# A change to a kernel

A Trainium2 kernel in Tile. Each change is traced through the code before it is run; then its result is given, and at the end why.

## The inputs

From the reference program:

~~~python
D_MODEL = 1024
BATCH = 1
SEQ = 1024
DEPTH = 1
DEC_BATCH = 1
DEC_SEQ = 1024
PAST_LEN = 128
HEAD_DIM = 64
N_HEADS = 8
N_KV = 2
GROUP = N_HEADS // N_KV
ATT_WIDTH = N_HEADS * HEAD_DIM
KV_WIDTH = N_KV * HEAD_DIM
GM_HEADS = 8
GM_HD = 64
GM_WIDTH = GM_HEADS * GM_HD
MIX_WIDTH = ATT_WIDTH + GM_WIDTH
IN_WIDTH = ATT_WIDTH + 2 * KV_WIDTH + 2 * GM_WIDTH
BLK = 128
WINDOW = 128
CHUNK = 128
N_BUCKETS = 32
MAX_DIST = 128
D_FF = int(math.ceil(8 * D_MODEL / 3 / 256) * 256)
EPS = 1e-6
NEG = -1e30
kernel_name = "hymba_style_window_gqa_gmlp_encoder"
_drawn_inputs = setup_inputs
def setup_inputs(seed: int = 0) -> dict:
    key = jax.random.key(seed)
    ks = jax.random.split(key, 20)
    f = jnp.float32
    nrm = lambda k, shape, s: jax.random.normal(k, shape, f) * s
    L = DEPTH
    return {
        "x_prompt": nrm(ks[0], (BATCH, SEQ, D_MODEL), 1.0),
        "x_sample": nrm(ks[1], (DEC_BATCH, DEC_SEQ, D_MODEL), 1.0),
        "rel_bias_table": nrm(ks[2], (N_BUCKETS, N_HEADS), 0.5),
        "norm1": 1.0 + nrm(ks[3], (L, D_MODEL), 0.05),
        "w_in": nrm(ks[4], (L, D_MODEL, IN_WIDTH), D_MODEL ** -0.5),
        "q_gain": 1.0 + nrm(ks[5], (L, HEAD_DIM), 0.05),
        "k_gain": 1.0 + nrm(ks[6], (L, HEAD_DIM), 0.05),
        "sink": nrm(ks[7], (L, N_HEADS), 0.5),
        "v_gain": 1.0 + nrm(ks[8], (L, GM_WIDTH), 0.05),
        "w_s": nrm(ks[9], (L, GM_HEADS, CHUNK, CHUNK), CHUNK ** -0.5),
        "b_s": 1.0 + nrm(ks[10], (L, GM_HEADS, CHUNK), 0.1),
        "attn_out_gain": 1.0 + nrm(ks[11], (L, ATT_WIDTH), 0.05),
        "gmlp_out_gain": 1.0 + nrm(ks[12], (L, GM_WIDTH), 0.05),
        "w_o": nrm(ks[13], (L, MIX_WIDTH, D_MODEL), MIX_WIDTH ** -0.5),
        "norm2": 1.0 + nrm(ks[14], (L, D_MODEL), 0.05),
        "w_gate": nrm(ks[15], (L, D_MODEL, D_FF), D_MODEL ** -0.5),
        "w_up": nrm(ks[16], (L, D_MODEL, D_FF), D_MODEL ** -0.5),
        "w_down": nrm(ks[17], (L, D_FF, D_MODEL), D_FF ** -0.5),
    }
def setup_inputs(seed=0):
    import zlib
    import numpy as np
    out = dict(_drawn_inputs(seed))
    spreads = {}
    factors = {'sink': 64.0, 'v_gain': 3.129, 'b_s': 3.565}
    for name, (base, spread) in spreads.items():
        noise = np.random.default_rng([zlib.crc32(name.encode()), seed]).standard_normal(out[name].shape)
        drawn = base * np.exp(spread * noise) if base else spread * noise
        out[name] = __import__('jax').numpy.asarray(drawn.astype(out[name].dtype))
    for name, factor in factors.items():
        out[name] = (out[name] * factor).astype(out[name].dtype)
    return out
~~~

## The kernel

This version passes the check below. Parts that the changes do not touch are left out, as marked.

~~~python
import math
from contextlib import ExitStack
import concourse.bass as bass
import concourse.tile as tile
from concourse import mybir
from concourse.masks import make_identity
from concourse._compat import with_exitstack
F32 = mybir.dt.float32
F32R = mybir.dt.float32r
F16 = mybir.dt.float16
AF = mybir.ActivationFunctionType
ALU = mybir.AluOpType
AX = mybir.AxisListType
P = 128
D = 1024
KD = D // P
NT = 16
TS = 8
NH = 8
NKV = 2
HD = 64
AW = 512
GW = 512
# ... lines 24 to 28 left out
GROUP = 4
# ... lines 30 to 44 left out
def plan_order(steps):
    seen = {}
    keys = []
    for n, (fn, _) in enumerate(steps):
        i = seen[fn.__name__] = seen.get(fn.__name__, -1) + 1
        keys.append((WHEN[fn.__name__][i] if WHEN else 0, n))
    return [n for _, n in sorted(keys)]
@with_exitstack
def kernel_body(
    ctx: ExitStack,
    tc: tile.TileContext,
    xn: bass.AP,
    xT: bass.AP,
    w_in: bass.AP,
    w_o: bass.AP,
    wg: bass.AP,
    wu: bass.AP,
    wd: bass.AP,
# ... lines 63 to 68 stand in the diff
):
    nc = tc.nc
    cp = ctx.enter_context(tc.tile_pool(name="cp", bufs=1))
    sm = ctx.enter_context(tc.tile_pool(name="sm", bufs=4))
    big = ctx.enter_context(tc.tile_pool(name="big", bufs=4))
    k4p = ctx.enter_context(tc.tile_pool(name="k4p", bufs=1))
# ... lines 75 to 81 stand in the diff
        return big.tile(list(shape), dt, tag="h16", name=name)
    def small(name, w, bufs=2, dt=F32):
        return sm.tile([P, w], dt, tag=f"s_{name}", name=name, bufs=bufs)
    def mm(name, shape):
        return psm.tile(list(shape), F32, tag="mm", name=name)
    def xx(name, shape):
        return psx.tile(list(shape), F32, tag="xx", name=name)
    def split_gain16(hi, lo, src, gain):
        nc.scalar.mul(hi, src, gain)
        nc.vector.scalar_tensor_tensor(lo, src, gain, hi, ALU.mult, ALU.subtract)
    load = nc.sync.dma_start
    store = nc.sync.dma_start
    ident = cp.tile([P, P], F32, name="ident")
    make_identity(nc, ident)
    nhalf = cp.tile([P, 16], F32, name="nhalf")
    nc.gpsimd.memset(nhalf, -0.5)
    pm = cp.tile([P, 2], F32, name="pm")
    nc.gpsimd.memset(pm[:, 0:1], -0.5)
    nc.gpsimd.memset(pm[:, 1:2], 0.5)
    onec = cp.tile([P, P], F32, name="onec")
    nc.gpsimd.memset(onec, 1.0)
    cst = cp.tile([P, 3 * KD + 2 * NH + 2], F32, name="cst")
    nc.sync.dma_start(cst, consts)
# ... lines 105 to 111 stand in the diff
    nc.vector.tensor_scalar(gsign, gprod, 0.0, -2.0, ALU.is_ge, ALU.mult)
    nc.vector.tensor_scalar_add(gsign, gsign, 1.0)
    nc.vector.tensor_mul(gprod, gprod, gsign)
    nc.vector.tensor_scalar_mul(gprod, gprod, -1.0 / math.sqrt(HD))
# ... lines 116 to 118 left out
    skc = cp.tile([P, NH], F32, name="skc")
    nc.vector.tensor_scalar(skc, sks, -1.0, SINK_CLAMP, ALU.mult, ALU.add)
    def rsqrt_mean(name, ms, w, eps, up=1.0):
        t = small(name + "_e", w)
        if up == 1.0:
            nc.vector.tensor_scalar_add(t, ms, eps)
        else:
            nc.vector.tensor_scalar(t, ms, eps, up**-2, ALU.add, ALU.mult)
        r = small(name + "_r", w)
        nc.gpsimd.tensor_tensor(r, t, nhalf[:, :w], ALU.pow)
        return r
    mix_a = [dr.tile([P, AW], F32, name=f"mix_a{t}") for t in range(NT)]
    xh_d = [dr.tile([P, 2, KD, P], F16, name=f"xh_d{t}") for t in range(NT)]
    gv_d = [dr.tile([P, GW], F32, name=f"gv_d{t}") for t in range(NT)]
# ... lines 133 to 139 stand in the diff
    rstd1 = [rstd_all[:, t : t + 1] for t in range(NT)]
    w_in_v = w_in.rearrange("(k p) c -> p k c", p=P)
    steps = []
    wq16 = h16("wq16", (P, 2, KD, 512), F16)
    misc = h16("misc", (P, 4096), F32)
    kv16 = misc[:, 0:2048].bitcast(F16).rearrange("p (z k c) -> p z k c", z=2, k=KD)
    ws16 = misc[:, 2048:3072].bitcast(F16).rearrange("p (z h c) -> p z h c", z=2, h=NH)
# ... lines 147 to 157 left out
    T = {}
# ... lines 159 to 161 left out
    def lazy(key, make):
        if key not in T:
            T[key] = make()
        return T[key]
    def tabs_rows():
        tabs = T["tabs"] = cp.tile([NKV * 16 + 1, NH], F32, name="tabs")
# ... lines 168 to 180 left out
    def warm_fill():
        T["warm"] = k4("S", "warm", (P, 512), F16)
        nc.vector.memset(T["warm"], 0.0)
    def warm_mm():
        ps = xx("ps_warm", [P, 512])
        for _ in range(8):
            nc.tensor.matmul(ps, T["warm"][:, 0:P], T["warm"], start=True, stop=True)
    def x0_load(k):
        xs = lazy(("xs0", k // 2), lambda: k4("XL", f"xs_s{k}", (P, 2, GROUP, P)))
        load(xs[:, k % 2], xT[0:GROUP, :, k, :].rearrange("t p j -> p t j"))
    def x0_hi(k):
        hi = lazy(("xh0", k // 2), lambda: k4("M", f"xh_s{k}", (P, 2, GROUP, P), F32R))
        nc.scalar.copy(hi[:, k % 2], T["xs0", k // 2][:, k % 2])
    def x0_lo(k):
        lo = lazy(("xl0", k // 2), lambda: k4("L", f"xl_s{k}", (P, 2, GROUP, P), F32R))
        hi = T["xh0", k // 2][:, k % 2]
        nc.vector.tensor_sub(lo[:, k % 2], T["xs0", k // 2][:, k % 2], hi.bitcast(F32))
    def wq_load(k):
        raw = lazy(("wqr", k // 2), lambda: k4("L", f"wqr{k}", (P, 2, AW)))
        load(raw[:, k % 2], w_in_v[:, k, 0:AW])
    def wq_raw(k):
        return T["wqr", k // 2][:, k % 2]
    def wq_hi(k):
        wt = T["wqt", k] = k4("S", f"wqt{k}", (P, 2, AW), F32R)
        nc.scalar.mul(wt[:, 0], wq_raw(k), g1s[:, k : k + 1])
# ... lines 206 to 301 left out
    def x16_mm(ps, x, w, ks):
        for k in ks:
            xh, xl = x[:, 0, k, :], x[:, 1, k, :]
# ... lines 305 to 349 left out
    def qkv_hi(k, kv):
        dst, src = (kv16, wkv_raw(k)) if kv else (wq16, wq_raw(k))
        nc.scalar.mul(dst[:, 0, k], src, g_of(S_QKV, k))
    def qkv_lo(k, kv):
        dst, src = (kv16, wkv_raw(k)) if kv else (wq16, wq_raw(k))
# ... lines 355 to 366 left out
    def g_load(z, n):
        src = w_in_v[:, 2 * n : 2 * n + 2, gc0[z] : gc0[z] + GW]
# ... lines 369 to 371 left out
        else:
            dst = g_block(z)[:, 2 * n + 2 : 2 * n + 4].rearrange("p k z c -> p k (z c)").bitcast(F32)
# ... lines 374 to 412 left out
    kT, vS, qT, live = {}, {}, {}, {}
# ... lines 414 to 422 left out
    def kv_mm(t, j):
# ... lines 424 to 429 left out
        for k in ks:
            xh, xl = x0(k, t)
# ... lines 432 to 437 left out
    def q_out(t):
        pq = pq0[t] if t < GROUP else T["pq", t]
        qk = qk_tile(t)
        dst = qk[:, 0:AW].rearrange("p (j v d) -> p v j d", v=NKV, d=HD)
        src = pq.rearrange("p (v j d) -> p v j d", v=NKV, d=HD)
# ... lines 443 to 469 left out
    def qk_sum(t):
        ss = T["ss", t] = small("qk_ss", 10)
# ... lines 472 to 483 left out
        nc.tensor.transpose(T["pk", t], T["qk", t][:, AW:640], ident)
# ... lines 485 to 487 left out
            nc.tensor.transpose(T["pt", t][:, j, :], T["qk", t][:, j * P : (j + 1) * P], ident)
# ... lines 489 to 497 left out
        nc.vector.scalar_tensor_tensor(k[:, 1, ks], T["pk", t], kg, k[:, 0, ks], ALU.mult, ALU.subtract)
# ... lines 499 to 506 left out
    def score_mm(t, hp):
        s = t // TS
        lo_b, nb, _ = band(t)
        W = nb * P
# ... lines 511 to 518 left out
    def score_out(t, hp, v):
        _, nb, off = band(t)
# ... lines 521 to 553 left out
    def p_hi(t, hp):
        W = band(t)[1] * P
        ph = T["ph", t, hp] = k4("M", f"ph{t}_{hp}", (P, 2, 2, W), F16)
        nc.scalar.copy(ph[:, 0], T["sc", t, hp][:, :, :W])
    def p_lo(t, hp):
        W = band(t)[1] * P
        ph = T["ph", t, hp]
        nc.vector.tensor_sub(ph[:, 1], T["sc", t, hp][:, :, :W], ph[:, 0])
    def p_turn(t, hp):
        W = band(t)[1] * P
        pT = T["pT", t, hp] = k4("L" if hp in (0, 3) else "M", f"pT{t}_{hp}", (P, 2, 2, W), F16)
        dst = pT.rearrange("p c j (b q) -> p (c j b) q", q=P)
        load(dst, T["ph", t, hp].rearrange("p c j w -> p (c j w)"), transpose=True)
    def pv_mm(t, hp, v):
        if ("po", t) not in T:
            T["po", t] = mm(f"po{t}", [P, NH, HD])
        lo_b, nb, _ = band(t)
# ... lines 571 to 689 left out
    def wo_gain_mm():
        T["psw"] = xx("ps_w", [P, KD])
        nc.tensor.matmul(T["psw"], onec, wss, start=True, stop=True)
    def wo_gain_add():
        tot = T["wtot"] = small("m", 1)
        nc.vector.tensor_reduce(tot, T["psw"], AX.X, ALU.add)
        nc.vector.tensor_scalar_add(tot, tot, 1e-37)
    def wo_gain_pow():
        r = T["wr"] = small("den", 1)
# ... lines 699 to 705 left out
    def wo_tiles(i):
        if i not in wo:
            wo[i] = [k4("M" if i < 4 else "L", f"wo{i}{c}", (P, 4, 512), F16) for c in "hl"]
        return wo[i]
    def wo_load(k, j):
        r = T["wraw", k, j] = k4("XN", f"wr{k + 4 * j}", (P, 2, 512))
        load(r, w_o[(k + 4 * j) * P : (k + 4 * j + 1) * P, :].rearrange("p (z d) -> p z d", z=2))
    def wo_mul(k, j):
        r = T["wraw", k, j]
        nc.scalar.mul(r, r, wgain[:, k + 4 * j : k + 4 * j + 1])
    def wo_block(k, i):
        return T["wraw", k, i // 2][:, i % 2]
    def wo_hi(k, i, b):
        nc.scalar.copy(wo_tiles(i)[0][:, k, :], wo_block(k, b))
# ... lines 720 to 722 left out
    def wo_sub(k, dst, a, b):
        nc.vector.tensor_sub(wo_block(k, dst), wo_block(k, a), wo_block(k, b))
    def wo6_load(z):
        st = T["wo6", z] = k4("XN", f"wq_{z}", (P, 2, 512))
        r0 = (4 + 2 * z) * P
        load(st, w_o[r0 : r0 + 2 * P, 512:D].rearrange("(k p) d -> p k d", p=P))
    def wo6_hi(k):
        nc.scalar.mul(wo_tiles(6)[0][:, k, :], T["wo6", k // 2][:, k % 2], wgain[:, 4 + k : 5 + k])
    def wo6_lo(k):
        w = wo_tiles(6)
        nc.vector.scalar_tensor_tensor(
            w[1][:, k, :], T["wo6", k // 2][:, k % 2], wgain[:, 4 + k : 5 + k], w[0][:, k, :], ALU.mult, ALU.subtract
        )
    EARLY = [(0, 0), (0, 1), (1, 0), (1, 1)]
    kss = cp.tile([P, 8], F32, name="kss")
    winvs, wsc = {}, {}
    n2r = cp.tile([P, 2], F32, name="n2_r")
    def norm_pair(name, total, mul, width=1):
        e = cp.tile([P, 2 * width], F32, name=name + "_e")
        r = cp.tile([P, 2 * width], F32, name=name + "_r")
        for j in range(2):
            nc.vector.tensor_scalar(e[:, j : j + 1], total, mul, 1e-37, ALU.mult, ALU.add)
        nc.gpsimd.tensor_tensor(r, e, pm, ALU.pow)
        return r
    def n2_sum():
        T["n2ss"] = small("m", 1)
        nc.scalar.activation(small("sums", KD), n2g, AF.Square, accum_out=T["n2ss"])
    def n2_mm():
        T["ps_n2"] = xx("ps_n2", [P, 1])
        nc.tensor.matmul(T["ps_n2"], onec, T["n2ss"], start=True, stop=True)
    def n2_add():
        e = T["n2e"] = small("den", 2)
        for j in range(2):
# ... lines 756 to 763 stand in the diff
        load(T["es", i], (wg, wu)[m][2 * p + i % 2].rearrange("p k c -> p (k c)"))
    def early_sum(i):
        nc.scalar.activation(T["es", i], T["es", i], AF.Square, accum_out=kss[:, i : i + 1])
    es_er = cp.tile([P, 2, 4], F32, name="es_er")
    for j, key in enumerate(EARLY):
        wsc[key], winvs[key] = es_er[:, 1, j : j + 1], es_er[:, 0, j : j + 1]
    def early_mm():
        T["ps_es"] = xx("ps_es", [P, 4, 2])
        nc.tensor.matmul(T["ps_es"], onec, kss, start=True, stop=True)
    def early_add():
        e = es_er[:, 0]
        nc.vector.tensor_reduce(e, T["ps_es"], AX.X, ALU.add)
        nc.vector.tensor_scalar(e, e, W_NORM**-2, 1e-37, ALU.mult, ALU.add)
    def early_pow():
        nc.gpsimd.tensor_tensor(es_er[:, 1], es_er[:, 0], nhalf[:, 0:4], ALU.pow)
    def early_out():
        e, r = es_er[:, 0], es_er[:, 1]
        nc.vector.tensor_mul(e, e, r)
        nc.vector.tensor_scalar_mul(e, e, n2r[:, 1:2])
    pairs = [(s * TS + q, s * TS + q + 4) for s in range(2) for q in range(4)]
    def mix_load(n, j, z):
        t = pairs[n][j]
        if ("mix", t) not in T:
            T["mix", t] = k4("XL", f"mix{t}")
        load(T["mix", t][:, z * 512 : (z + 1) * 512], (mix_a, mix_g)[z][t])
    def res_load(n, j):
        t = pairs[n][j]
        T["xr", t] = k4("XN", f"xr{t}")
        load(T["xr", t], xn[t])
    def mix_turn(n, j, z):
        t = pairs[n][j]
        pt = T["pm", n, 2 * j + z] = xx(f"pm{t}_{z}", [P, 4, P])
        for c in range(4):
            k = z * 4 + c
            nc.tensor.transpose(pt[:, c, :], T["mix", t][:, k * P : (k + 1) * P], ident)
    def o_sc(n):
        if ("osc", n) not in T:
            T["osc", n] = h16(f"sc{n}", (P, 8, 4, P), F32)
        return T["osc", n]
    def o_ops(n, i):
        if ("omo", n, i // 2) not in T:
            T["omo", n, i // 2] = k4("S", f"mo{n}_{i // 2}", (P, 2, 2, 4, P), F16)
        tl = T["omo", n, i // 2][:, i % 2]
        return tl[:, 0], tl[:, 1]
# ... lines 808 to 811 left out
    def mo_hi(n, i):
        nc.scalar.copy(o_ops(n, i)[0], o_src(n, i))
    def mo_lo(n, i):
        hi, lo = o_ops(n, i)
        nc.vector.tensor_sub(lo, o_src(n, i), hi)
    def mo_copy(n):
        nc.scalar.copy(o_sc(n)[:, 0], T["pm", n, 2])
    def mo_comb(n, c):
# ... lines 820 to 822 left out
        elif c == 2:
            nc.vector.tensor_sub(s2, s1, T["pm", n, 0])
        elif c == 3:
# ... lines 826 to 828 left out
    def o_product(n, i, part):
        bank = "abacdcd"[i]
        if i in (0, 1, 3, 4) and part == 0:
            T["w", n, bank] = mm(f"w{bank}{n}", [P, 512])
        ps, first, last = T["w", n, bank], i in (0, 1, 3, 4), True
        hi, lo = o_ops(n, i)
        for k in (2 * part, 2 * part + 1):
            wh, wl = wo[i][0][:, k, :], wo[i][1][:, k, :]
            more = dict(skip_group_check=not first)
            nc.tensor.matmul(ps, hi[:, k, :], wh, start=first and k == 0, stop=False, **more)
            nc.tensor.matmul(ps, hi[:, k, :], wl, start=False, stop=False, **more)
            nc.tensor.matmul(ps, lo[:, k, :], wh, start=False, stop=last and k == 3, **more)
    def o_flat(n, i):
        return o_sc(n)[:, i].rearrange("p a b -> p (a b)")
    def o_u2(n):
        nc.scalar.copy(o_flat(n, 5), T["w", n, "a"])
    def o_p7(n):
        nc.scalar.copy(o_flat(n, 6), T["w", n, "c"])
    def o_p5(n):
        nc.scalar.copy(o_flat(n, 7), T["w", n, "d"])
    def o_comb(n, c):
# ... lines 850 to 852 left out
        elif c == 1:
            nc.vector.tensor_add(p7, p7, u2)
        elif c == 2:
            nc.vector.tensor_add(o_flat(n, 0), T["w", n, "c"], u2)
        elif c == 3:
            nc.vector.tensor_add(p7, p7, p5)
        else:
            nc.vector.tensor_add(u2, T["w", n, "d"], u2)
    def o_done(n, j, z):
        x = T["xr", pairs[n][j]]
# ... lines 863 to 868 stand in the diff
        xs = T["x1", t] = k4("L", f"xs{t}")
        ms = T["ms1", t] = small("x_ms", 1)
        nc.scalar.activation(xs, T["xr", t], AF.Square, scale=1.0 / 32.0, accum_out=ms)
    def x1_eps(t):
# ... lines 873 to 959 stand in the diff
        p = visits[v][0]
        w = (wg, wu)[m]
        raws[key] = []
        for c in range(2):
            r = k4(tag or ("XL", "XN")[m], f"raw{v}_{m}_{c}", (P, KD, P))
            load(r, w[2 * p + c])
            raws[key].append(r)
    junk_e = []
    def square_sum(src, acc):
        if not junk_e:
            junk_e.append(k4("XN", "junk_e"))
        nc.scalar.activation(junk_e[0], src, AF.Square, accum_out=acc)
    def key_sum(key):
        ss = small("mx", 2)
        for c in range(2):
            square_sum(raws[key][c].rearrange("p k c -> p (k c)"), ss[:, c : c + 1])
        wsc[key] = ss
    def key_scale(key):
        p, m = key
        ss = wsc[key]
        ps = xx(f"pks{p}_{m}", [P, 2])
        nc.tensor.matmul(ps, onec, ss, start=True, stop=True)
        tot = small("m", 1)
        nc.vector.tensor_reduce(tot, ps, AX.X, ALU.add)
        e = small("den", 2)
        for j in range(2):
            nc.vector.tensor_scalar(e[:, j : j + 1], tot, W_NORM**-2, 1e-37, ALU.mult, ALU.add)
        r = small(("f", "sums")[m], 2)
        nc.gpsimd.tensor_tensor(r, e, pm, ALU.pow)
        iv = small(("rs", "v_ms")[m], 1)
        nc.vector.tensor_mul(iv, r[:, 1:2], n2r[:, 1:2])
        wsc[key], winvs[key] = r[:, 0:1], iv
    def raw_blocks(key):
        r0, r1 = raws[key]
        return r0[:, 0:4, :], r0[:, 4:8, :], r1[:, 0:4, :], r1[:, 4:8, :]
    def prep_comb(key, i, z):
        nm = "_".join(map(str, key))
        a11, a12, a21, a22 = raw_blocks(key)
        if (key, i // 2) not in ssum:
            ssum[key, i // 2] = k4("S", f"{('ss', 'st')[i // 2]}{nm}", (P, 2, 4, P))
        dst = ssum[key, i // 2]
        if i == 1 and z == 0:
            nc.vector.tensor_add(dst[:, 0], a21, a22)
        elif i == 1:
            nc.vector.tensor_sub(dst[:, 1], dst[:, 0], a11)
        elif z == 0:
            nc.vector.tensor_sub(dst[:, 0], a11, a21)
        else:
            nc.vector.tensor_sub(dst[:, 1], a12, ssum[key, 0][:, 1])
    def prep_src(key, i):
        a11, a12, _, a22 = raw_blocks(key)
# ... lines 1011 to 1013 left out
    def prep_hi(key, i):
        nm = "_".join(map(str, key))
        if (key, "t", i // 2) not in wops:
            wops[key, "t", i // 2] = k4("M", f"op{nm}_{i}", (P, 2, 2, 4, P), F16)
        op = wops[key, i] = wops[key, "t", i // 2][:, i % 2]
        nc.scalar.mul(op[:, 0], prep_src(key, i), wsc[key])
    def prep_lo(key, i):
        op = wops[key, i]
        nc.vector.scalar_tensor_tensor(op[:, 1], prep_src(key, i), wsc[key], op[:, 0], ALU.mult, ALU.subtract)
    def prep_op(key, i):
        if i in (1, 3):
            prep_comb(key, i, 0)
            prep_comb(key, i, 1)
        prep_hi(key, i)
        prep_lo(key, i)
    def product(key, s, i, ps, first, last):
        op = wops[key, i]
        th, tl = tops[s, i]
        for k in range(4):
            more = dict(skip_group_check=not first)
            nc.tensor.matmul(ps, op[:, 0, k, :], th[:, k, :], start=first and k == 0, stop=False, **more)
            nc.tensor.matmul(ps, op[:, 0, k, :], tl[:, k, :], start=False, stop=False, **more)
# ... lines 1036 to 1038 left out
    def last_step(i):
        for fn in last.get(i, ()):
            fn()
    asum = [cp.tile([P, 2 * NP], F32, name=f"asum{s}") for s in range(2)]
    wdss = cp.tile([P, NF], F32, name="wdss")
    def wd_sum(c):
# ... lines 1045 to 1072 stand in the diff
        key = (v, m)
        nm = f"{v}_{m}_{s}"
        bank = (mm, xx)[m]
        iv = winvs[key]
        if m == 0:
            gates[s, p] = [k4("S", f"g{s}_{p}_{c}", (P, 2, 512)) for c in range(2)]
        g0, g1 = gates[s, p]
        ua = k4("S", f"ua{nm}", (P, 2, 512))
        ub = k4("S", f"ub{nm}", (P, 2, 512))
        u2, p7, p5 = ua[:, 0], ub[:, 0], ub[:, 1]
        nxt = (v + 1, 0)
# ... lines 1084 to 1133 stand in the diff
            nc.vector.scalar_tensor_tensor(g, src, iv, g, ALU.mult, ALU.mult)
        out_ = gate if m == 0 else up
        pa = bank(f"pa{nm}", [P, 512])
        product(key, s, 0, pa, True, True)
        nc.scalar.copy(u2, pa)
# ... lines 1139 to 1148 left out
        nc.scalar.copy(p7, pc)
# ... lines 1150 to 1152 left out
        nc.scalar.copy(p5, pd)
# ... lines 1154 to 1166 left out
        if m == 1:
            del gates[s, p]
            for c, g in ((1, g1), (0, g0)):
                col = slice(2 * p + c, 2 * p + c + 1)
                square_sum(g.rearrange("p a b -> p (a b)"), asum[s][:, col])
            sa = k4("S", f"sa{s}_{p}", (P, 2, 512))
            sb = k4("S", f"sb{s}_{p}", (P, 2, 512))
# ... lines 1174 to 1178 left out
            for i, a in enumerate(acts):
                store(act_d[i][:, p, s, :], a)
    def add(fn, *args):
        steps.append((fn, args))
    def scale(j):
        for fn in (scale_mm, scale_add, scale_pow, scale_out):
            add(fn, j)
    def x_norm(t):
        for fn in (xn_load, xn_sum, xn_eps, xn_pow):
# ... lines 1188 to 1193 left out
        for fn in (x_hi, x_lo, x_turn, x_store):
# ... lines 1195 to 1199 left out
        for fn in (k_out, v_hi, v_lo, qk_sq, qk_sum, qk_pow, qk_scale, k_turn, q_turn, k_hi, k_lo, q_hi, q_lo):
            add(fn, t)
    def attention(t):
        for hp in range(4):
# ... lines 1204 to 1211 left out
        for fn in (sink_arg, sink_exp, inv_sum):
            add(fn, t)
        for hp in range(4):
            for v in range(NKV):
                add(pv_mm, t, hp, v)
        for fn in (o_out, o_sq, o_eps, o_pow, o_scale, o_store):
# ... lines 1218 to 1244 left out
        for fn in (x0_hi, x0_lo, wq_hi, wq_lo):
            add(fn, k)
        for part in range(3):
# ... lines 1248 to 1297 left out
    for fn in (ws_hi, ws_lo, vg_sum, vg_add, vg_pow, vg_out):
# ... lines 1299 to 1308 left out
    def wo_prep(k):
# ... lines 1310 to 1315 left out
        for dst, a, b in ((0, 1, 0), (1, 3, 1), (3, 3, 0), (2, 2, 3)):
            add(wo_sub, k, dst, a, b)
# ... lines 1318 to 1321 left out
        for fn in (gm_load, gm_y, gm_sq, gm_eps, gm_pow, gm_norm, gm_hi, gm_lo, gm_mm, gm_s):
# ... lines 1323 to 1327 left out
        for fn in (gu_out, gu_mul, gu_sq, gu_eps, gu_pow, gu_scale, gu_store):
# ... lines 1329 to 1336 left out
        if n in (6, 8, 10, 12):
            wo_prep((n - 6) // 2)
    for z in range(2):
        add(wo6_load, z)
# ... lines 1341 to 1347 stand in the diff
            for z in range(2):
                add(mix_load, n, j, z)
                add(mix_turn, n, j, z)
        for j in range(2):
            add(res_load, n, j)
        add(mo_copy, n)
        for i, c in ((0, None), (2, None), (5, 1), (3, 3), (4, None), (1, 2), (6, 4)):
            if c is not None:
                add(mo_comb, n, c)
# ... lines 1357 to 1382 stand in the diff
            for part in range(2):
                add(o_product, n, i, part)
            if i == 0:
                add(o_u2, n)
            elif i == 1:
                add(o_comb, n, 0)
            elif i == 2:
                add(o_done, n, 0, 0)
            elif i == 3:
                add(o_p7, n)
            elif i == 4:
                add(o_p5, n)
                add(o_comb, n, 1)
            elif i == 5:
# ... lines 1397 to 1401 left out
            else:
                add(o_comb, n, 4)
                add(o_done, n, 0, 1)
                x1_norm(t)
# ... lines 1406 to 1414 stand in the diff
    for fn in (early_mm, early_add, early_pow, early_out):
        add(fn)
    add(load_raw, (0, 0), "S")
    add(load_raw, (0, 1))
    for i in range(7):
        if i in (1, 3):
            add(prep_comb, (0, 0), i, 0)
            add(prep_comb, (0, 0), i, 1)
        add(prep_hi, (0, 0), i)
# ... lines 1424 to 1431 stand in the diff
    def all_sum(name, cols, mul):
        w = cols.shape[1]
        ps = xx(f"ps{name}", [P, w])
        nc.tensor.matmul(ps, onec, cols, start=True, stop=True)
        tot = cp.tile([P, 1], F32, name=name + "_t")
        nc.vector.tensor_reduce(tot, ps, AX.X, ALU.add)
        return norm_pair(name, tot, mul)
    wds = []
    blocks = [p for p, ss in visits if 1 in ss]
    def load_wd(p):
        if p < 4:
            if p % 2 == 0:
                wds.append(h16(f"wd{p}", (P, 2, 2, 2, 512), F32))
# ... lines 1445 to 1447 left out
        else:
            parts = [k4("L" if p < 10 else "M", f"wd{p}_{j}", (P, 2, 512)) for j in range(2)]
        for j in range(2):
            c = 2 * blocks[p] + j
            load(parts[j], wd[c * P : (c + 1) * P, :].rearrange("p (z d) -> p z d", z=2))
# ... lines 1453 to 1456 left out
    def act_scale(s):
        asc[s] = all_sum(f"asr{s}", asum[s], A_NORM**-2)
        dinv[s] = cp.tile([P, 1], F32, name=f"dinv{s}")
        nc.vector.tensor_mul(dinv[s], asc[s][:, 1:2], wdr[0][:, 1:2])
    def down_prep(i, p, late=None):
        st = k4("XL", f"as{i}_{p}", (P, 2, 512))
        load(st, act_d[i][:, blocks[p]])
        if i == 0:
            load_wd(p)
        x1, x2 = wblk[p][0][:, 0], wblk[p][0][:, 1]
        x3, x4 = wblk[p][1][:, 0], wblk[p][1][:, 1]
        a = k4("S", f"a{i}_{p}", (P, 2, 2, 512), F16)
        w = {0: x1, 2: x3, 3: x2, 5: x3, 4: x1, 6: x4}.get(i)
        if i == 1:
            wt = k4("M", f"wt{p}", (P, 512))
            w = wt
            nc.vector.tensor_sub(x1, x2, x1)
            nc.vector.tensor_sub(w, x4, x1)
            nc.vector.tensor_sub(x3, x3, w)
        elif i == 3:
            nc.vector.tensor_sub(w, x4, x2)
        wop = k4("M", f"wop{i}_{p}", (P, 2, 512), F16)
# ... lines 1479 to 1481 left out
        if late is None:
# ... lines 1483 to 1488 left out
    def down_mm(banks, group, first, last, more, which=(0, 1)):
        for b in range(8):
# ... lines 1491 to 1493 left out
            cs = slice(q * P, (q + 1) * P)
# ... lines 1495 to 1515 left out
    def y_load(i):
# ... lines 1517 to 1519 left out
        else:
            pairs = [k4("XN" if c < 3 else "S", f"y{i}_{c}", (P, 2, 512)) for c in range(4)]
# ... lines 1522 to 1533 left out
    for fn in late:
# ... lines 1535 to 1540 left out
    for n, (i, p) in enumerate(steps):
# ... lines 1542 to 1547 left out
        if p == 0 and not more:
            banks = [(mm, xx)[b // 4](f"pd{i}_{b}", [P, 512]) for b in range(8)]
        if n == len(steps) - 2:
            held = ops
        else:
            group = [held, ops] if n == len(steps) - 1 else [ops]
            down_mm(banks, group, p == 0 and not more, p == NP - 1, more)
        if i in corner and p == 2:
            ys = y_load(i)
        if i in (4, 5, 6) and p == 6:
            for b in range(8):
                src = (vb if i == 4 else ub)[:, b]
                nc.vector.scalar_tensor_tensor(ys[b], src, dinv[b // 4], ys[b], ALU.mult, ALU.add)
        if p < NP - 1:
            continue
        if i == 3:
            vb = h16("vb", (P, 8, 512), F32)
        for b in range(8):
            u, ps = ub[:, b], banks[b]
            if i == 0:
                nc.scalar.copy(u, ps)
            elif i == 1:
                nc.vector.tensor_add(u, ps, u)
            elif i == 3:
                nc.vector.tensor_add(vb[:, b], ps, u)
            else:
                t, sl = rows_of(b, i)
                nc.vector.scalar_tensor_tensor(ys[b], ps, dinv[b // 4], ys[b], ALU.mult, ALU.add)
                store(out[t][:, sl], ys[b])
_OUT_SHAPE = (NT, P, D)
# ... lines 1578 to 1593 left out
def _layout(inputs):
    import numpy as np
    a = {k: np.asarray(v) for k, v in inputs.items()}
    x = np.concatenate([a["x_prompt"], a["x_sample"]], axis=1).reshape(NT, P, D)
    xT = x.reshape(NT, P, KD, P).transpose(0, 3, 2, 1)
    def cols(w):
        return w[0].reshape(KD, P, NF, P).transpose(2, 1, 0, 3)
    def per_part(v):
        return v.reshape(-1, P).T
    both = [np.concatenate([a[k]] * 2, axis=1).reshape(P, 1) for k in ("q_gain", "k_gain")]
    sink = np.broadcast_to(a["sink"].reshape(1, NH), (P, NH))
    gains = np.concatenate([a["attn_out_gain"], a["gmlp_out_gain"]], axis=1)
    consts = [per_part(a["norm1"]), per_part(gains), per_part(a["norm2"]), sink, a["b_s"][0].T, *both]
    consts = np.concatenate(consts, axis=1)
    arrays = [
# ... lines 1609 to 1612 left out
        ("wg", cols(a["w_gate"])),
        ("wu", cols(a["w_up"])),
        ("wd", a["w_down"][0]),
# ... lines 1616 to 1621 stand in the diff
    return [(n, np.ascontiguousarray(v)) for n, v in arrays]
def kernel(**inputs):
    import concourse.bacc as _bacc
# ... lines 1625 to 1631 stand in the diff
        args.append(
            nc.dram_tensor(f"in_{name}_dram", a.shape, _mybir.dt.from_np(a.dtype), kind="ExternalInput").ap()
        )
# ... lines 1635 to 1638 left out
    y = r.results[0]["out_0_dram"].reshape(2, 1, TS * P, D)
    return y[0], y[1]
~~~

## The check

Each version is built for the chip and then run in the instruction-level simulator with its race detector on. The run must end, and the outputs must be finite and agree with the reference within bounds. A version can fail by a data race, a semaphore race, a deadlock, NaN or inf, wrong values, a read of memory that it has not written, or a refusal by the build. The simulator fills memory that was never written with NaN and refuses most reads of bytes that still belong to an earlier tile. Tile gives a tile its slot at its first write; tiles of one tag take their slots in the order in which the code first writes them, while other ready work may be reordered; a deadlock over slots is found when the kernel is built.

## Change 1, to the kernel above

~~~diff
--- before.py
+++ after.py
@@ -63,6 +63,7 @@
     wsT: bass.AP,
     consts: bass.AP,
     vg: bass.AP,
+    n2: bass.AP,
     tab: bass.AP,
     onehot: bass.AP,
     out: bass.AP,
@@ -75,7 +76,7 @@
     psm = ctx.enter_context(tc.tile_pool(name="psm", bufs=4, space=bass.MemoryType.PSUM))
     psx = ctx.enter_context(tc.tile_pool(name="psx", bufs=4, space=bass.MemoryType.PSUM))
     dr = ctx.enter_context(tc.tile_pool(name="dr", bufs=1, space=bass.MemoryType.DRAM))
-    slots = {"L": 12, "M": 8, "XL": 3, "XN": 3, "S": 9}
+    slots = {"L": 12, "M": 8, "XL": 4, "XN": 4, "S": 11}
     def k4(tag, name, shape=(P, D), dt=F32):
         return k4p.tile(list(shape), dt, tag=tag, name=name, bufs=slots[tag])
     def h16(name, shape=(P, KD, 512), dt=F32R):
@@ -105,7 +106,6 @@
     g1s, gos, n2g = (cst[:, n * KD : (n + 1) * KD] for n in range(3))
     sks, bss = (cst[:, 3 * KD + n * NH : 3 * KD + (n + 1) * NH] for n in range(2))
     qgs, kgs = (cst[:, 3 * KD + 2 * NH + n : 3 * KD + 2 * NH + n + 1] for n in range(2))
-    n2s = cp.tile([P, KD], F32, name="n2s")
     gains = cp.tile([P, 4], F32, name="gains")
     qg, kg, gprod, gsign = (gains[:, n : n + 1] for n in range(4))
     nc.vector.tensor_mul(gprod, qgs, kgs)
@@ -133,7 +133,7 @@
     gu_d = {t: dr.tile([P, GW], F32, name=f"gu_d{t}") for t in AHEAD}
     mix_g = [dr.tile([P, GW], F32, name=f"mix_g{t}") for t in range(NT)]
     x1_d = [dr.tile([P, D], F32, name=f"x1_d{t}") for t in range(NT)]
-    t_d = [[dr.tile([P, 4, 512], F32, name=f"t_d{s}_{i}") for i in range(7)] for s in range(2)]
+    nat_d = [[dr.tile([512, 2 - j // 3, 2, 512], F16, name=f"nat_d{s}_{j}") for j in range(4)] for s in range(1)]
     act_d = [dr.tile([P, NF // 2, 2, 512], F32, name=f"act_d{i}") for i in range(7)]
     row_d = dr.tile([NH, 512], F32, name="row_d")
     rstd_all = cp.tile([P, NT], F32, name="rstd_all")
@@ -756,8 +756,11 @@
             nc.vector.tensor_scalar(e[:, j : j + 1], T["ps_n2"], H_NORM**-2, 1e-37, ALU.mult, ALU.add)
     def n2_pow():
         nc.gpsimd.tensor_tensor(n2r, T["n2e"], pm, ALU.pow)
+    def n2_load():
+        T["n2row"] = k4("XL", "n2row")
+        nc.sync.dma_start(T["n2row"], n2.to_broadcast([P, D]))
     def n2_out():
-        nc.vector.tensor_scalar_mul(n2s, n2g, n2r[:, 0:1])
+        nc.vector.tensor_scalar_mul(T["n2row"], T["n2row"], n2r[:, 0:1])
     def early_load(i):
         p, m = EARLY[i // 2]
         T["es", i] = k4("XL", f"es{i}")
@@ -863,6 +866,7 @@
         src = {(0, 0): T["w", n, "a"], (1, 0): o_flat(n, 0), (1, 1): o_flat(n, 6), (0, 1): o_flat(n, 5)}[j, z]
         sl = slice(z * 512, (z + 1) * 512)
         nc.vector.scalar_tensor_tensor(x[:, sl], src, winv, x[:, sl], ALU.mult, ALU.add)
+    r1s = cp.tile([P, TS], F32, name="r1s")
     def x1_store(t):
         store(x1_d[t], T["xr", t])
     def x1_sq(t):
@@ -873,87 +877,106 @@
         e = T["e1", t] = small("x_e", 1)
         nc.vector.tensor_scalar_add(e, T["ms1", t], EPS)
     def x1_pow(t):
-        r = T["r1", t] = small("a_r", 1)
+        r = T["r1", t] = r1s[:, t - TS : t - TS + 1] if t >= TS else small("a_r", 1)
         nc.gpsimd.tensor_tensor(r, T["e1", t], nhalf[:, :1], ALU.pow)
     def x1_scale(t):
-        nc.scalar.mul(T["x1", t], T["xr", t], T["r1", t])
-    B11, T2, B21, T3, T1, T4, B22 = range(7)
-    def h2_turn(t, z):
-        pt = T["ph2", t, z] = xx(f"ph{t}_{z}", [P, 4, P])
-        for j in range(4):
-            k = z * 4 + j
-            nc.tensor.transpose(pt[:, j, :], T["x1", t][:, k * P : (k + 1) * P], ident)
-    def h2_out(t, z):
-        if ("hf", t) not in T:
-            T["hf", t] = k4("L", f"hf{t}", (P, KD, P))
-        for j in range(4):
-            k = z * 4 + j
-            nc.scalar.mul(T["hf", t][:, k, :], T["ph2", t, z][:, j, :], n2s[:, k : k + 1])
+        nc.vector.scalar_tensor_tensor(T["x1", t], T["xr", t], T["r1", t], T["n2row"], ALU.mult, ALU.mult)
     def h2_cs(t):
         s, i = divmod(t, TS)
         q = i % 4
         return s, slice(q * P, (q + 1) * P)
-    def h2_store(t, z):
+    def h2_block(t, i):
+        if i in (0, 2):
+            return T["x1", t][:, 256 * i : 256 * i + 512]
+        if i == 6:
+            return T["x1", t + 4][:, 512:D]
+        return T["hc", t, int(i == 3 or i == 5)][:, int(i in (1, 5))]
+    def h2_comb(t, c):
+        b11, b21 = (T["x1", t][:, 512 * z : 512 * z + 512] for z in range(2))
+        b12, b22 = (T["x1", t + 4][:, 512 * z : 512 * z + 512] for z in range(2))
+        dst = lazy(("hc", t, c // 2), lambda: k4("L", f"hc{t}_{c // 2}", (P, 2, 512)))[:, c % 2]
+        if c == 0:
+            nc.vector.tensor_sub(dst, b12, b11)
+        elif c == 1:
+            nc.vector.tensor_sub(dst, b22, T["hc", t, 0][:, 0])
+        elif c == 2:
+            nc.vector.tensor_sub(dst, b22, b12)
+        else:
+            nc.vector.tensor_sub(dst, b21, T["hc", t, 0][:, 1])
+    def h2_pack(t, j):
+        return lazy(("hp", t, j), lambda: k4("S", f"hp{t}_{j}", (P, 2, 2, 512), F16))
+    def h2_hi(t, i):
+        nc.scalar.copy(h2_pack(t, i // 2)[:, i % 2, 0], h2_block(t, i))
+    def h2_lo(t, i):
+        pk = h2_pack(t, i // 2)[:, i % 2]
+        nc.vector.tensor_sub(pk[:, 1], h2_block(t, i), pk[:, 0])
+    def h2_store(t, j):
         s, cs = h2_cs(t)
-        if t % TS < 4:
-            op = (B11, B21)[z]
-        else:
-            op = B22
-        store(t_d[s][op][:, :, cs], T["hf", t][:, 4 * z : 4 * z + 4, :])
-    def h2_comb(t, c):
-        def b(j, z):
-            return T["hf", t - 4 + 4 * j][:, 4 * z : 4 * z + 4, :]
-        dst = lazy(("ta", t, c // 2), lambda: k4("L", f"t{'ab'[c // 2]}{t}", (P, 2, 4, P)))[:, c % 2]
-        if c == 0:
-            nc.vector.tensor_sub(dst, b(1, 0), b(0, 0))
-        elif c == 1:
-            nc.vector.tensor_sub(dst, b(1, 1), T["ta", t, 0][:, 0])
-        elif c == 2:
-            nc.vector.tensor_sub(dst, b(1, 1), b(1, 0))
-        else:
-            nc.vector.tensor_sub(dst, b(0, 1), T["ta", t, 0][:, 1])
-    def h2_cstore(t, c):
-        s, cs = h2_cs(t)
-        store(t_d[s][(T1, T2, T3, T4)[c]][:, :, cs], T["ta", t, c // 2][:, c % 2])
-    tops = {}
-    top16 = {}
-    traw = {}
-    def top_load(s, i, z, tag="XL"):
-        traw[s, i, z] = k4(tag, f"tr{s}_{i}_{z}", (P, 2, 512))
-        load(traw[s, i, z], t_d[s][i][:, 2 * z : 2 * z + 2, :])
+        n = 1 if j == 3 else 2
+        store(nat_d[s][j][cs, 0:n], h2_pack(t, j)[:, 0:n])
+    tops, top16 = {}, {}
     def top_pair(s, i):
         if (s, i) not in tops:
             if i < 4:
-                if (s, i // 2) not in top16:
-                    top16[s, i // 2] = h16(f"top{s}_{i}", (P, 2, 2, 4, 512), F16)
-                tl = top16[s, i // 2][:, i % 2]
+                tl = lazy(("top16", s, i // 2), lambda: h16(f"top{s}_{i}", (P, 2, 2, 4, 512), F16))[:, i % 2]
                 tops[s, i] = (tl[:, 0], tl[:, 1])
             else:
                 tops[s, i] = tuple(k4("L", f"top{s}_{i}{c}", (P, 4, 512), F16) for c in "hl")
         return tops[s, i]
-    def top_hi(s, i, z):
-        nc.scalar.copy(top_pair(s, i)[0][:, 2 * z : 2 * z + 2, :], traw[s, i, z])
-    def top_lo(s, i, z):
-        hi, lo = top_pair(s, i)
-        zs = slice(2 * z, 2 * z + 2)
-        nc.vector.tensor_sub(lo[:, zs, :], traw[s, i, z], hi[:, zs, :])
-    def top_src(t, i):
-        if i in (0, 2):
-            return T["hf", t][:, 2 * i : 2 * i + 4, :]
-        return T["ta", t + 4, int(i == 3)][:, int(i == 1)]
-    def part_hi(t, i):
+    def h2_turn(t, j):
         s, cs = h2_cs(t)
-        nc.scalar.copy(top_pair(s, i)[0][:, :, cs], top_src(t, i))
-    def part_lo(t, i):
+        top_pair(s, 2 * j)
+        top_pair(s, 2 * j + 1)
+        dst = T["top16", s, j].rearrange("p i z k c -> p (i z k) c")[:, :, cs]
+        load(dst, h2_pack(t, j).rearrange("p i z d -> p (i z d)"), transpose=True)
+    def top_turn(s, i, z):
+        load(top_pair(s, i)[z], nat_d[s][i // 2][:, i % 2, z], transpose=True)
+    LATE = (0, 2, 6, 4, 3, 1, 5)
+    def late_load(t):
+        for u in (t, t + 4):
+            T["x1", u] = k4("XL" if u == t else "XN", f"xl{u}")
+            load(T["x1", u], x1_d[u])
+    def late_scale(t):
+        nc.vector.scalar_tensor_tensor(T["x1", t], T["x1", t], T["r1", t], T["n2row"], ALU.mult, ALU.mult)
+    def late_block(t, i):
+        u, z = {0: (t, 0), 4: (t, 0), 2: (t, 1), 5: (t, 1), 3: (t + 4, 0), 6: (t + 4, 1), 1: (t + 4, 1)}[i]
+        return T["x1", u][:, 512 * z : 512 * z + 512]
+    def late_split(t, i):
+        n = LATE.index(i)
+        pk = lazy(("lp", t, n // 2), lambda: k4("S", f"lp{t}_{n // 2}", (P, 2, 2, 512), F16))[:, n % 2]
+        src = late_block(t, i)
+        nc.scalar.copy(pk[:, 0], src)
+        nc.vector.tensor_sub(pk[:, 1], src, pk[:, 0])
         s, cs = h2_cs(t)
-        hi, lo = top_pair(s, i)
-        nc.vector.tensor_sub(lo[:, :, cs], top_src(t, i), hi[:, :, cs])
-    def top_conv(s, i, z):
-        top_hi(s, i, z)
-        top_lo(s, i, z)
+        pair = top_pair(s, i)
+        if i < 4:
+            dst = T["top16", s, i // 2][:, i % 2].rearrange("p z k c -> p (z k) c")[:, :, cs]
+            load(dst, pk.rearrange("p z d -> p (z d)"), transpose=True)
+        else:
+            for z in range(2):
+                load(pair[z][:, :, cs], pk[:, z], transpose=True)
+    def late_comb(t, i):
+        a, b = {4: (3, 0), 3: (6, 3), 1: (6, 4), 5: (2, 1)}[i]
+        nc.vector.tensor_sub(late_block(t, i), late_block(t, a), late_block(t, b))
+    def late_steps():
+        for t in range(TS, TS + 4):
+            yield lambda: late_load(t)
+            for u in (t, t + 4):
+                yield lambda: late_scale(u)
+            for i in (0, 2, 6):
+                yield lambda: late_split(t, i)
+            def both():
+                late_comb(t, 4)
+                late_comb(t, 3)
+            yield both
+            for i in (4, 3):
+                yield lambda: late_split(t, i)
+            for i in (1, 5):
+                yield lambda: late_comb(t, i)
+                yield lambda: late_split(t, i)
     raws, wops, ssum = {}, {}, {}
     NP = NF // 2
-    visits = [(0, (0,))] + [(p, (0, 1)) for p in range(1, NP)] + [(0, (1,))]
+    visits = [(p, (0,)) for p in range(3)] + [(p, (0, 1)) for p in range(3, NP)] + [(p, (1,)) for p in range(3)]
     mats = [(v, m, s) for v, (p, ss) in enumerate(visits) for s in ss for m in range(2)]
     def load_raw(key, tag=None):
         v, m = key
@@ -1045,28 +1068,12 @@
         st = k4("XL", f"wds{c}")
         load(st, wd[c * P : (c + 1) * P, :])
         nc.scalar.activation(st, st, AF.Square, accum_out=wdss[:, c : c + 1])
-    tq = [(i, z) for i in range(7) for z in range(2)]
-    tn = [0]
-    def top_step():
-        k = tn[0]
-        tn[0] += 1
-        if k % 2 == 0:
-            if k >= 4:
-                top_conv(1, *tq[k // 2 - 2])
-            top_load(1, *tq[k // 2])
-        elif k == 2 * len(tq) - 1:
-            top_conv(1, *tq[-2])
-            top_conv(1, *tq[-1])
+    second = late_steps()
     wd_next = iter(range(NF))
     def wd_step():
         c = next(wd_next, None)
         if c is not None:
             wd_sum(c)
-    def soon(key, i):
-        if i == 0:
-            load_raw(key, "XN")
-        for j in {2: (0, 1), 3: (2, 3), 4: (4,), 5: (5,), 6: (6,)}.get(i, ()):
-            prep_op(key, j)
     def matrix(n):
         v, m, s = mats[n]
         p, ss = visits[v]
@@ -1084,50 +1091,41 @@
         live = v + 1 < len(visits)
         def prep(i):
             first, final = s == ss[0], s == ss[-1]
-            if v == 0:
-                if m == 0:
-                    prep_op((0, 1), i)
-                else:
-                    soon((1, 0), i)
-                top_step()
-                return
-            if v == 1 and first:
-                if m == 0:
-                    soon((1, 1), i)
-                top_step()
-                if m == 0:
-                    return
-            elif m == 0 and first:
-                prep_op((v, 1), i)
-                if live and i == 0:
-                    load_raw(nxt)
+            for step in second:
+                step()
+                break
             if n == len(mats) - 1:
                 last_step(i)
+            if m == 0 and first:
+                prep_op((v, 1), i)
             if not live:
                 return
+            if m == 1 and final:
+                prep_op(nxt, i)
+            if len(ss) == 1:
+                key = (v + 1, m)
+                if i == 0:
+                    load_raw(key)
+                if i == 3 and key not in EARLY:
+                    key_sum(key)
+                if i == 5 and key not in EARLY:
+                    key_scale(key)
+                return
+            if m == 0 and first and i == 0:
+                load_raw(nxt)
             if m == 1 and first:
-                if v == 1:
-                    if i == 3:
-                        load_raw(nxt)
-                elif i == 1:
+                if i == 1:
                     key_sum(nxt)
-                if v > 1 and i in ((3, 5, 6) if v < 6 else (3, 5)):
+                if i in ((3, 5, 6) if v < 9 else (3, 5)):
                     wd_step()
             if m == 0 and final:
                 if i == 0:
-                    if v == 1:
-                        key_sum(nxt)
-                    else:
-                        key_scale(nxt)
+                    key_scale(nxt)
                     load_raw((v + 1, 1))
-                if i == 2 and v == 1:
-                    key_scale(nxt)
                 if i == 4:
                     key_sum((v + 1, 1))
-            if m == 1 and final:
-                prep_op(nxt, i)
-                if i == 5:
-                    key_scale((v + 1, 1))
+            if m == 1 and final and i == 5:
+                key_scale((v + 1, 1))
         def gate(dst, src):
             nc.scalar.activation(dst, src, AF.Silu, scale=iv)
         def up(g, src):
@@ -1341,7 +1339,7 @@
         for k in (2 * z, 2 * z + 1):
             add(wo6_hi, k)
             add(wo6_lo, k)
-    for fn in (n2_sum, n2_mm, n2_add, n2_pow, n2_out):
+    for fn in (n2_load, n2_sum, n2_mm, n2_add, n2_pow, n2_out):
         add(fn)
     def mix_prep(n):
         for j in range(2):
@@ -1357,26 +1355,18 @@
             add(mo_hi, n, i)
             add(mo_lo, n, i)
     def x1_norm(t):
-        for fn in (x1_store, x1_sq, x1_eps, x1_pow, x1_scale):
+        for fn in (x1_store, x1_sq, x1_eps, x1_pow):
             add(fn, t)
-    def part(t, i):
-        add(part_hi, t, i)
-        add(part_lo, t, i)
+        if t < TS:
+            add(x1_scale, t)
     def h2(t):
-        for z in range(2):
-            add(h2_turn, t, z)
-            add(h2_out, t, z)
-            if t < 4:
-                part(t, 2 * z)
-            elif t % TS < 4 or z == 1:
-                add(h2_store, t, z)
-        if t % TS >= 4:
-            for c in range(4):
+        for c, i in ((None, 0), (None, 2), (0, 4), (1, 1), (2, 3), (3, 5), (None, 6)):
+            if c is not None:
                 add(h2_comb, t, c)
-                if t < TS and c in (1, 2):
-                    part(t - 4, 2 * c - 1)
-                else:
-                    add(h2_cstore, t, c)
+            add(h2_hi, t, i)
+            add(h2_lo, t, i)
+        for j in range(4):
+            add(h2_turn if t < 4 and j < 2 else h2_store, t, j)
     def pair(n):
         t, u = pairs[n]
         for i in range(7):
@@ -1406,9 +1396,8 @@
     for n in range(len(pairs)):
         mix_prep(n)
         pair(n)
-        for t in pairs[n]:
-            h2(t)
         if n < 4:
+            h2(pairs[n][0])
             for i in (2 * n, 2 * n + 1):
                 add(early_load, i)
                 add(early_sum, i)
@@ -1424,8 +1413,7 @@
         add(prep_lo, (0, 0), i)
     for i in (4, 5, 6):
         for z in range(2):
-            for fn in (top_load, top_hi, top_lo):
-                add(fn, 0, i, z)
+            add(top_turn, 0, i, z)
     for n in plan_order(steps):
         fn, args = steps[n]
         fn(*args)
@@ -1616,6 +1604,7 @@
         ("wsT", a["w_s"][0].transpose(2, 0, 1)),
         ("consts", consts),
         ("vg", a["v_gain"].reshape(1, GW)),
+        ("n2", a["norm2"].reshape(1, D)),
         ("tab", a["rel_bias_table"]),
         ("onehot", _bucket_onehot()),
     ]
@@ -1625,7 +1614,7 @@
     import concourse.tile as _tile
     from concourse import mybir as _mybir
     from concourse.bass_utils import run_bass_kernel_spmd as _run
-    nc = _bacc.Bacc("TRN2", target_bir_lowering=False, num_devices=1)
+    nc = _bacc.Bacc("TRN2", target_bir_lowering=False, num_devices=1, dynamic_dma_scratch_size=256)
     arrays, args = {}, []
     for name, a in _layout(inputs):
         arrays[f"in_{name}_dram"] = a
~~~

### Trace

1. The hunks in order.
- New input `n2`, [1, D].
- Tag counts: XL 3→4, XN 3→4, S 9→11.
- `n2s` (32 B) removed from `cp`.
- DRAM `t_d` replaced by fp16 `nat_d`, s=0 only.
- `n2_load` puts `n2row` in XL; `n2_out` scales it.
- `r1s` [P, 8] holds the s=1 rstd values. `x1_scale` moves to Vector. PE transposes become DMA transposes (`h2_turn`, `top_turn`, `late_split`). `late_comb` works in place. `visits` is reshaped.
- `top_step` gives way to the generator `second`; `prep` is rewritten.
- Step lists: `n2_load` added, `h2` runs only for `pairs[n][0]`, n<4. `top_turn` covers i=4,5,6.
- Input list gains `n2`; scratch becomes 256.

2. Space. Before: 12+8+3+3+9 = 35 tiles of 4096 B = 143360, plus `h16` 4 x 16384 = 65536, total 208896. The Trainium skill gives 224 KiB active less 16 KiB scratch, about 208 KiB, leaving about 3,900 B for `cp` and `sm`. After: 39 x 4096 = 159744, plus 65536 = 225280. If the argument shrinks the carveout to 256 B, about 3,700 B remain beside the 225280. `n2s` and `r1s` cancel at 32 B each.
The printed `cp` tiles, padded to 32 B: ident 512, nhalf 64, pm 32, onec 512, cst 192, gains 32, skc 32, rstd_all 64, kss 32, n2_r 32, es_er 32, asum 192, wdss 96, r1s 32, tabs 32. That is 1888. Three `all_sum` sets add about 288 and `dinv` 64, giving 2240. About 1400 B remain for `sm` and unseen `cp` tiles. Printed `small` tags are eleven, ten at 64 B and `qk_ss` at 128, 768 in all. The remainder is in omitted lines, so the total cannot be formed. It is tight but not shown over.

3. Does the small scratch starve a software DMA? `load`, `store` and `n2_load` are all `nc.sync`, hence HWDGE, which has no SBUF descriptor ring. No printed line issues a DMA from gpsimd. Closed as far as printed.

4. Is `n2row` written before use? `for fn in (n2_load, n2_sum, n2_mm, n2_add, n2_pow, n2_out)` precedes `mix_prep(0)`, and `x1_scale` follows. The value norm2·n2r[:,0] laid along d replaces `n2s` laid along partitions; x1 is in natural layout, so this is right. `plan_order` uses `WHEN[fn.__name__]`; `WHEN` is in omitted, unchanged lines. A filled table would lack the new names, an empty one gives code order; no verdict rests on it.

5. `h2_comb` for t=0. c=0: b12-b11, old T1, index 4, and `h2_block(4)` gives hc0[:,0]. c=1: b22-T1, index 1, hc0[:,1]. c=2: b22-b12, index 3, hc1[:,0]. c=3: b21-T2, index 5, hc1[:,1]. i=6 is x1[t+4][:,512:]. All seven agree with the removed `b(j, z)` code. Packs: i=0..6 go to pack i//2, half i%2; j=3 fills only half 0, and `n = 1 if j == 3 else 2` stores only that half, so no unwritten bytes are read.

6. DMA transposes. `h2_turn`: source [128, 2·2·512 = 2048], destination [128, 16, 128]; block (i z k) receives columns k·128+p on partition p. That is the `[p, k, c]` form `product` reads, and the same shape of call as `p_turn`. `h2_pack` is fully written (i=2j, 2j+1, hi and lo) before. `top_turn`: source [512, 512] fp16 from `nat_d`, destination [128, 4, 512]. Rows of `nat_d` are written by t=0..3 through `cs` of 128 each, 512 in all. i=4,5 use j=2, i=6 uses j=3 half 0. The Trainium skill requires 2-byte dtype, SBUF destination, partition dim a multiple of 16 and HWDGE; fp16 on sync satisfies these. It warns of concurrent transposing streams; all printed transposes issue from sync, one stream. Is a same-queue DRAM store ordered before `top_turn`? Queue order is not enough, but `nat_d` are tracked tiles, so the dependency carries a semaphore.

7. `late_comb` in place. Splits 0, 2, 6 run first. Then 4: block(t,0) = b12-b11, over b11. 3: block(t+4,0) = b22-b12, over b12, which 4 has already read. 1: block(t+4,1) = b22-T1, over b22, last needed by 3 and split 6. 5: block(t,1) = b21-T2. Each equals step 5. `LATE.index` places the seven in lp0..lp3, each half written before its own DMA.

8. Generator. Each lambda runs before the generator advances, so `t`, `u`, `i` are current. `break` does not close it, because `second` still holds it. Per t the steps are 1+2+3+1+2+4 = 13, total 52. Visits 0, 1, 2 give six matrices and visit 3 two more for s=0. With seven `prep` calls each that is 56 before the first s=1 product; step 51 falls in matrix 7 at i=2. All `tops[1, i]` are complete in time.

9. XL and XN slots. Matrix 0: XL = n2row, xl8, raw(1,0)x2 = 4. XN = raw(0,1)x2, xl12 = 3. Matrix 1, i=0: raw(1,1) takes two XN, raw(0,1) having been consumed in matrix 0. At i=6 late step 13 loads xl9/xl13; xl8/xl12 ended at step 12 (i=5). Then junk_e: XN = xl13, raw(1,1)x2, junk_e = 4. Matrix 2: raw(2,0) replaces raw(1,0), whose preps ended in matrix 1. Matrix 7: late steps end at i=2, `wd_step` starts at i=3, so XL has a slot. No cycle.

10. L: during pairs, wo[4..6] hold 6, x1 2, hc 2 = 10 of 12. Later tops for s=0 take 6 and s=1 6 = 12. M: wops(v,0) 4 plus wops(v,1) 4 = 8. S in an m=1 matrix: gates 2, ua/ub 2, ssum 2, lp 1 or 2, so at most 8 of 11 before sa/sb. `big` holds four top16 tiles. These close.

11. Key order. (2,0): load, sum, scale in matrix 2 at i=0, 3, 5; its preps are in matrix 3. (3,1): matrix 5, preps in matrix 6. Visit 10 to 11: load, sum, scale through the two-s branch; `prep_op(nxt)` in the last matrix. Visit 11 keys are not in `EARLY`, so they are rescaled. Visit 13: `not live` returns after `prep_op((13, 1), i)`. `wd_step`: v=3..8 give 18, v=9, 10 give 4, total 22 = NF, so `wdss` is full.

12. `T["r1", t]` for t=8..15 is `r1s` column t-8, all written by `x1_pow` before `late_scale`; `x1_d[t]` is stored by `x1_store` for every t. Both closed.

13. No fault was found. The riskiest new access is the in-place `late_comb` feeding `late_split`, closed by `a, b = {4: (3, 0), 3: (6, 3), 1: (6, 4), 5: (2, 1)}[i]` with its order. The leftover risk is SBUF space in the about 3,700 B and the unseen schedule table. The forecast is a pass.

Verdict before the run: it passes the check (chance of passing: 77 in 100).

### Result

The version passed the check.

## Why change 1 passed

A near version deadlocked:

~~~text
DeadlockException: Deadlock detected!
Tile xr14_7457 (needed by I-7458, InstDMACopy from kernel.py::795) is waiting for a slot of tag 'XN' of pool 'k4p' (bufs=4); all of that tag's slots are held by xr10_7455, xr12_7121, xr13_7289, xr9_7287.
Tile xl9_8119 (needed by I-8120, InstDMACopy from kernel.py::938) is waiting for a slot of tag 'XL' of pool 'k4p' (bufs=4); all of that tag's slots are held by n2row_6255, raw1_0_0_7841, raw1_0_1_7843, xl8_7834.
If the tiles on a line above must be live at the same time, raise bufs= for their tag or give some of them another tag.
  line 1623, in kernel: with _tile.TileContext(nc) as tc:
~~~

From that version to this one:

~~~diff
--- before.py
+++ after.py
@@ -937,4 +937,6 @@
             T["x1", u] = k4("XL" if u == t else "XN", f"xl{u}")
             load(T["x1", u], x1_d[u])
+    def late_scale(t):
+        nc.vector.scalar_tensor_tensor(T["x1", t], T["x1", t], T["r1", t], T["n2row"], ALU.mult, ALU.mult)
     def late_block(t, i):
         u, z = {0: (t, 0), 4: (t, 0), 2: (t, 1), 5: (t, 1), 3: (t + 4, 0), 6: (t + 4, 1), 1: (t + 4, 1)}[i]
@@ -961,5 +963,5 @@
             yield lambda: late_load(t)
             for u in (t, t + 4):
-                yield lambda: x1_scale(u)
+                yield lambda: late_scale(u)
             for i in (0, 2, 6):
                 yield lambda: late_split(t, i)
~~~

The build's slot check is where this could most easily have broken: the norm of the second half is deferred into the matrix loop. `late_load` refills `T["x1", u]` from `x1_d`, and `late_scale` reads that same tile in place. Each `xr` tile of t = 8..15 therefore has its last reader in the pair phase, at `x1_store` or `x1_sq`, and XN recycles.

The near version called `x1_scale(u)` there, whose source is `T["xr", t]`. Those reads run only in the late steps, so all eight second-half `xr` tiles wait for late readers while XN has four slots. The message shows this: `xr14_7457` waits and the holders are `xr10`, `xr12`, `xr13` and `xr9`. The tiles' releases stand behind work that comes after `xr14`. The second line, `xl9` waiting behind `n2row`, `raw1_0_0`, `raw1_0_1` and `xl8`, is likely a consequence, since `xl8` cannot finish its late steps; the message does not give that chain.

Two rules decide it: a tile keeps its slot until its last accessor, in line with the held slots that the message lists, and tiles of one tag take slots in written order, which the check's text states. The near version gave no program, so nothing reached a chip.

The trace in hindsight. The forecast was right. Step 9 came closest: it counted the live tiles of tags XL and XN, the `xl` tiles among them, and found at most four of each tag. It began at matrix 0 and never counted XN in the pair phase, where the near version stuck. Step 12 followed `r1s` and `x1_d` into `late_scale` but did not say that this frees `xr`. The pass settles step 2's open SBUF total and step 4's doubt about `WHEN`. Step 8 assumed seven `prep` calls per matrix, which rests on left-out lines.

To carry over. When a step is moved far past the loop that fills its operands, list every tile it still reads and count how many of that tag then stay live against its slots. A reload into a new tile frees the old one only if the moved step reads the new tile.
